# A change to a kernel

A Trainium2 kernel in Tile for eight cores. Each change is traced through the code before it is run; then its result is given, and at the end why.

## The inputs

From the reference program:

~~~python
D_MODEL = 1024
BATCH = 1
SEQ = 256
DEPTH = 1
DEC_BATCH = 1
DEC_SEQ = 256
PAST_LEN = 128
H_GDN = 8
DK_GDN = 128
DV_GDN = 128
W_GDN = H_GDN * DV_GDN
CONV_K = 5
CHUNK = 64
H_MLA = 8
Q_LORA = 384
KV_LORA = 256
D_NOPE = 128
D_ROPE = 64
D_V_MLA = 128
W_MLA = H_MLA * D_V_MLA
ROPE_THETA = 10000.0
Q_BLOCK = 128
H_MEM = 4
D_MEM = 128
W_MEM = H_MEM * D_MEM
N_MEM = 256
N_BRANCH = 3
EPS = 1e-6
W_QKV = H_GDN * (2 * DK_GDN + DV_GDN)
SPLIT_SIZES = (W_QKV, 4 * H_GDN, W_GDN, Q_LORA, KV_LORA + D_ROPE, W_MLA, W_MEM, W_MEM, N_BRANCH * D_MODEL)
D_IN = sum(SPLIT_SIZES)
kernel_name = "hybrid_gdn_mla_memory_encoder"
_drawn_inputs = setup_float32
def setup_float32(seed: int = 0) -> dict:
    key = jax.random.key(0)
    ks = jax.random.split(key, 24)
    f32 = jnp.float32
    def nrm(k, shape, fan_in):
        return jax.random.normal(k, shape, f32) * fan_in ** -0.5
    def gain(k, shape):
        return 1.0 + 0.02 * jax.random.normal(k, shape, f32)
    dt = jnp.exp(jax.random.uniform(ks[6], (DEPTH, 2, H_GDN), f32, math.log(1e-3), math.log(0.1)))
    return {
        "x_prompt": jax.random.normal(ks[0], (BATCH, SEQ, D_MODEL), f32),
        "x_sample": jax.random.normal(ks[1], (DEC_BATCH, DEC_SEQ, D_MODEL), f32),
        "mem_prompt": jax.random.normal(ks[2], (BATCH, N_MEM, D_MODEL), f32),
        "mem_sample": jax.random.normal(ks[3], (DEC_BATCH, N_MEM, D_MODEL), f32),
        "attn_norm_gain": gain(ks[4], (DEPTH, D_MODEL)),
        "w_in": nrm(ks[5], (DEPTH, D_MODEL, D_IN), D_MODEL),
        "conv_w": nrm(ks[7], (DEPTH, CONV_K, W_QKV), CONV_K),
        "a_log": jnp.log(jax.random.uniform(ks[8], (DEPTH, 2, H_GDN), f32, 1.0, 16.0)),
        "dt_bias": dt + jnp.log(-jnp.expm1(-dt)),
        "gdn_norm_gain": gain(ks[9], (DEPTH, DV_GDN)),
        "q_norm_gain": gain(ks[10], (DEPTH, Q_LORA)),
        "w_q_up": nrm(ks[11], (DEPTH, Q_LORA, H_MLA * (D_NOPE + D_ROPE)), Q_LORA),
        "kv_norm_gain": gain(ks[12], (DEPTH, KV_LORA)),
        "w_kv_up": nrm(ks[13], (DEPTH, KV_LORA, H_MLA * (D_NOPE + D_V_MLA)), KV_LORA),
        "mem_norm_gain": gain(ks[14], (DEPTH, D_MODEL)),
        "w_mem_kv": nrm(ks[15], (DEPTH, D_MODEL, 2 * W_MEM), D_MODEL),
        "w_br_gdn": nrm(ks[16], (DEPTH, W_GDN, D_MODEL), W_GDN),
        "w_br_mla": nrm(ks[17], (DEPTH, W_MLA, D_MODEL), W_MLA),
        "w_br_mem": nrm(ks[18], (DEPTH, W_MEM, D_MODEL), W_MEM),
        "w_out": nrm(ks[19], (DEPTH, D_MODEL, D_MODEL), D_MODEL),
        "final_norm_gain": gain(ks[20], (D_MODEL,)),
    }
def setup_float32(seed=0):
    import zlib
    import numpy as np
    out = dict(_drawn_inputs(seed))
    spreads = {}
    factors = {'attn_norm_gain': 5.648,
     'gdn_norm_gain': 8.0,
     'q_norm_gain': 8.0,
     'kv_norm_gain': 8.0,
     'mem_norm_gain': 8.0,
     'final_norm_gain': 2.947}
    for name, (base, spread) in spreads.items():
        noise = np.random.default_rng([zlib.crc32(name.encode()), seed]).standard_normal(out[name].shape)
        drawn = base * np.exp(spread * noise) if base else spread * noise
        out[name] = __import__('jax').numpy.asarray(drawn.astype(out[name].dtype))
    for name, factor in factors.items():
        out[name] = (out[name] * factor).astype(out[name].dtype)
    return out
def setup_inputs():
    return {k: jnp.asarray(v).astype(jnp.bfloat16) for k, v in setup_float32(0).items()}
~~~

## The kernel

This version passes the check below. Parts that the changes do not touch are left out, as marked.

~~~python
from contextlib import ExitStack
import numpy as np
import ml_dtypes
import concourse.bass as bass
from concourse import mybir
AF = mybir.ActivationFunctionType
OP = mybir.AluOpType
BF = mybir.dt.bfloat16
F16 = mybir.dt.float16
F32 = mybir.dt.float32
U8 = mybir.dt.uint8
RG = [list(range(8))]
EPS = 1e-6
# ... lines 14 to 22 left out
def _consts():
# ... lines 24 to 33 left out
    masks = np.zeros((128, 2, 7, 128), np.uint8)
    for n, b in enumerate([1, 2, 4, 8, 16, 32, 64]):
        low = (k // (2 * b) == c // (2 * b)) & ((k // b) % 2 == 1) & ((c // b) % 2 == 0)
        masks[:, 0, n] = low
        masks[:, 1, n] = low.T
# ... lines 39 to 44 left out
    return cb, masks.reshape(128, 14 * 128), tok, np.ascontiguousarray(qcs)
def kernel(tc, ins, outs):
# ... lines 47 to 50 left out
    tok_d = nc.inline_tensor(tok_np, name="kc_tok")
    qcs_d = nc.inline_tensor(qcs_np, name="kc_qcs")
    pid = nc.sync.partition_id()
    pid_v = nc.vector.partition_id()
    pid_t = nc.tensor.partition_id()
    w_in = ins["w_in"][0]
    SYNC = mybir.DependencyInfo(mybir.DependencyClass.Sync, mybir.DependencyReason.SCHED_ONLY)
    NOSYNC = mybir.DependencyInfo(mybir.DependencyClass.NoSync, mybir.DependencyReason.SCHED_ONLY)
# ... lines 59 to 66 stand in the diff
            return sb.tile(shape, dt, name=name, tag=tag, bufs=bufs)
        def PS(name, dt=F32):
            return pc.tile([128, 512] if dt == F32 else [128, 1024], dt, name=name, tag="ps")
        def PF(name, dt=F32):
            return pf_.tile([128, 512] if dt == F32 else [128, 1024], dt, name=name, tag="pf")
        hist = []
        tanhs = []
        def load(out, in_, dep=None):
# ... lines 75 to 79 left out
            hist.append(d)
            return d
        def wcols(name, src, n, off, nk=8, tag=None, dep=None):
            t = S([128, nk, n], BF, name, tag, 1)
            load(t[:], src[:, off].rearrange("(k p) c -> p k c", p=128), dep)
            return t
        def dcol(base, width=128):
            return bass.ds(pid * width + base, width)
        def flat2(ap):
            return ap.rearrange("p s t -> p (s t)")
        xa = [S([128, 1024], BF, f"xa{t}", f"xa{t}", 1) for t in range(4)]
        memx = S([64, 1024], BF, "memx")
# ... lines 92 to 110 stand in the diff
        nc.scalar.dma_start(out=rows[21:22, :], in_=ins["gdn_norm_gain"][:, :])
# ... lines 112 to 117 stand in the diff
        wq = wcols("wq", w_in, 128, dcol(0), tag="wA1")
        wv = wcols("wv", w_in, 128, dcol(2048), tag="wA2")
# ... lines 120 to 131 stand in the diff
        qcs = S([128, 256], F32, "qcs")
        load(qcs[:], qcs_d[:, :])
        wqm = wcols("wqm", w_in, 128, bass.ds((pid // 2) * 128 + 5856, 128))
        wze = wcols("wze", w_in, 128, bass.ds((pid // 2) * 128 + 6368, 128))
        wmk = wcols("wmk", ins["w_mem_kv"][0], 128, bass.ds((pid // 2) * 128, 128))
        wmv = wcols("wmv", ins["w_mem_kv"][0], 128, bass.ds((pid // 2) * 128 + 512, 128))
        ident = cb[:, 0, :]
# ... lines 139 to 143 left out
        nc.vector.memset(epst[:, 0:1], EPS)
# ... lines 145 to 147 left out
        mhalf = S([128, 2], F32, "mhalf")
        nc.vector.memset(mhalf[:], -0.5)
        xpad = []
        for t in range(3):
            xp = S([128, 2, 260], BF, f"xpad{t}")
            nc.vector.memset(xp[:, :, 0:2], 0.0)
            nc.vector.memset(xp[:, :, 258:260], 0.0)
            xpad.append(xp)
        junk = S([128, 512], BF, "junk")
        junkv = S([128, 512], BF, "junkv")
        id16 = S([128, 128], F16, "id16")
        cols = S([128, 37], F32, "cols")
        hT = S([128, 8, 2, 256], F16, "hT")
        psab = PF("psab")
        ssx = [S([128, 4], F32, f"ssx{t}") for t in range(4)]
        xg = [S([128, 512], F16, f"xg{t}", f"T{t // 2}{t % 2}", 2) for t in range(4)]
        dg = [S([128, 128], F16, f"dg{t}") for t in range(4)]
        phs = {}
        def st_sq(t):
# ... lines 167 to 173 stand in the diff
            nc.scalar.activation(ssx[t][:, 0:1], ssx[t][:, 3:4], AF.Exp, scale=-0.5)
            nc.vector.tensor_scalar(dg[t][:], id16[:], ssx[t][:, 0:1], None, op0=OP.mult)
            for hf in range(2):
                ph = PS(f"ph{t}{hf}")
                ph4 = ph[:].rearrange("p (k t) -> p k t", k=4)
                for k in range(4):
                    src = xa[t][:, k * 128:(k + 1) * 128] if hf == 0 else xg[t][:, k * 128:(k + 1) * 128]
                    nc.tensor.matmul(ph4[:, k, :], src, dg[t][:], start=True, stop=True)
                phs[t, hf] = ph4
        def st_ev(t):
            for hf in range(2):
                dst = hT[:, 4 * hf:4 * hf + 4, t // 2, (t % 2) * 128:(t % 2 + 1) * 128]
                if hf == 0:
                    nc.vector.tensor_tensor(dst, phs[t, 0], cols[:, 0:4].unsqueeze(2).to_broadcast([128, 4, 128]), op=OP.mult)
                else:
                    nc.scalar.copy(dst, phs[t, 1])
        def st_ab(t):
            for k in range(8):
                nc.tensor.matmul(psab[:, t * 32:(t + 1) * 32],
                                 hT[:, k, t // 2, (t % 2) * 128:(t % 2 + 1) * 128], wab[:, k, :],
                                 start=(k == 0), stop=(k == 7))
        st_sq(0)
        nc.vector.tensor_copy(id16[:], ident)
        st_sq(1)
        st_rs(0)
        psr = PS("psr", BF)
        nc.tensor.transpose(psr[:, 0:8], rows[0:8, :], ident[0:8, 0:8])
        nc.vector.tensor_copy(cols[:, 0:8], psr[:, 0:8])
        st_sq(2)
        st_rs(1)
# ... lines 204 to 215 stand in the diff
                    for k in range(8):
                        nc.tensor.matmul(ps[:, s * 256:(s + 1) * 256], w[:, k, :], hT[:, k, s, :], start=(k == 0), stop=(k == 7))
            else:
                for k in range(8):
                    nc.tensor.matmul(ps[:], w[:, k, :], flat2(hT[:, k, :, :]), start=(k == 0), stop=(k == 7))
        def projg(w, ps):
            for k in range(8):
                nc.tensor.matmul(ps[:], w[:, k, :], flat2(hT[:, k, :, :]), start=(k == 0), stop=(k == 7))
                if k % 4 == 3:
                    yield
# ... lines 226 to 241 stand in the diff
                n = 5 * t + j
                (nc.vector if t == 1 else nc.gpsimd).tensor_scalar(diag[:, n, :], ident, cols[:, 22 + n:23 + n], None, op0=OP.mult)
        Vb = [[[S([128, 2, 128], BF, f"V{l}{d}{s}") for s in range(2)] for d in range(2)] for l in range(7)]
        W1 = [[S([128, 2, 128], BF, f"W1{d}{s}") for s in range(2)] for d in range(2)]
        idb = ident.unsqueeze(1).to_broadcast([128, 2, 128])
# ... lines 247 to 264 stand in the diff
        ab16 = ab[:].rearrange("p t w -> p (t w)")
        nc.vector.scalar_tensor_tensor(aab[:], ab16, -1.0, ab16, op0=OP.mult, op1=OP.max)
        nc.scalar.activation(aab[:], aab[:], AF.Exp, scale=-1.0)
        ln_ab = nc.scalar.activation(aab[:], aab[:], AF.Ln, scale=1.0, bias=1.0)
        sp = S([128, 4, 4], F32, "sp")
# ... lines 270 to 278 stand in the diff
                nc.tensor.matmul(p2[:], diag[:, 5 * t + j, :], xpad[t][:, :, j:j + 256], start=(j == 0), stop=(j == 4))
            th = S([128, 512], F32, f"th{t}", "th", 2)
# ... lines 281 to 286 stand in the diff
        pq = PS("pq")
# ... lines 288 to 296 stand in the diff
            nc.tensor.matmul(psg[:, t0 * 2:t0 * 2 + 1], tri[0], gpos[:, t0, 0:1], start=True, stop=True)
            nc.tensor.matmul(psg[:, t1 * 2:t1 * 2 + 1], tri[0], gpos[:, t1, 0:1], start=True, stop=False)
            nc.tensor.matmul(psg[:, t1 * 2:t1 * 2 + 1], ones, gpos[:, t0, 0:1], start=False, stop=True)
            nc.tensor.matmul(psg[:, t1 * 2 + 1:t1 * 2 + 2], tri[1], gpos[:, t1, 1:2], start=True, stop=True)
            nc.tensor.matmul(psg[:, t0 * 2 + 1:t0 * 2 + 2], tri[1], gpos[:, t0, 1:2], start=True, stop=False)
            nc.tensor.matmul(psg[:, t0 * 2 + 1:t0 * 2 + 2], ones, gpos[:, t1, 1:2], start=False, stop=True)
        gcol = S([128, 8], F32, "gcol")
        nc.vector.tensor_copy(gcol[:], psg[:, 0:8])
        D = [[None, None], [None, None]]
        def decay(d, s):
            t0, t1 = 2 * s, 2 * s + 1
            g0 = gpos[:, t0, d:d + 1].to_broadcast([128, 128])
            g1 = gpos[:, t1, d:d + 1].to_broadcast([128, 128])
            pd = PS(f"pd{d}{s}")
            ga, gb = (g0, g1) if d == 0 else (g1, g0)
# ... lines 312 to 315 left out
            nc.tensor.matmul(sl(fa), ident, big[d], start=False, stop=True)
            nc.tensor.matmul(sl(1), ga, ones, start=True, stop=False)
            nc.tensor.matmul(sl(1), gb, tri[d], start=False, stop=True)
            nc.tensor.matmul(sl(fb), ga, ones, start=True, stop=False)
            nc.tensor.matmul(sl(fb), gb, tri[d], start=False, stop=False)
            nc.tensor.matmul(sl(fb), ident, big[d], start=False, stop=True)
            Dt = S([128, 3, 128], BF, f"D{d}{s}")
# ... lines 323 to 334 stand in the diff
            for j in range(2):
# ... lines 336 to 346 stand in the diff
            nc.tensor.matmul(psk[:, t:t + 1], sqk[:, t * 128:(t + 1) * 128], ones[:, 0:1], start=True, stop=True)
# ... lines 348 to 356 stand in the diff
        nc.vector.reciprocal(rk2[:], ssk[:])
        sqs = S([128, 4], F32, "sqs")
        nc.gpsimd.tensor_tensor(sqs[:], ssk[:], half[:], op=OP.pow)
        nbp = S([128, 4, 2], F32, "nbp")
        nc.vector.scalar_tensor_tensor(nbp[:], beta[:], -1.0, rk2[:].unsqueeze(2).to_broadcast([128, 4, 2]), op0=OP.mult, op1=OP.mult)
        NT = [S([128, 2, 3, 128], BF, f"NT{d}") for d in range(2)]
# ... lines 363 to 375 stand in the diff
        def pscore(s):
            nc.scalar.copy(Qb[s][:].rearrange("p a b -> p (a b)"), psA["Q", s][:])
            for d in range(2):
                a, n = (0, 0) if d == 0 else (2, 1)
                nc.gpsimd.tensor_tensor(PT[d][:, s, n:n + 2, :], Qb[s][:, a:a + 2, :], D[d][s][:, n:n + 2, :], op=OP.mult)
                a, n = (3, 2) if d == 0 else (0, 0)
                nc.gpsimd.tensor_tensor(PT[d][:, s, n, :], Qb[s][:, a, :], D[d][s][:, n, :], op=OP.mult)
# ... lines 383 to 390 left out
                        dst[:, :, s, :].rearrange("p k (r t) -> p k r t", r=8),
                        src[:, :, s * 32:(s + 1) * 32], remote_sem=recv, repeat="R p k t -> S p k R t")
                cc.wait_inc(recv, inc, acquire=[dst[:]])
        def gather(dst, src, pat="R p f -> S p R f"):
            with tc.collective(replica_groups=RG, shared_outs=[dst[:]], sems=1) as cc:
# ... lines 396 to 433 stand in the diff
        def mem_own():
            sm_ = S([64, 2], F32, "ssm")
            for hf in range(2):
                nc.scalar.activation(junk[0:64, :], memx[:, hf * 512:(hf + 1) * 512], AF.Square, accum_out=sm_[:, hf:hf + 1])
            s1 = S([64, 2], F32, "ssm1")
            nc.vector.tensor_tensor(s1[:, 0:1], sm_[:, 0:1], sm_[:, 1:2], op=OP.add)
            nc.vector.tensor_scalar(s1[:, 1:2], s1[:, 0:1], 1.0 / 1024, EPS, op0=OP.mult, op1=OP.add)
            rm = S([64, 1], F32, "rm")
            nc.gpsimd.tensor_tensor(rm[:], s1[:, 1:2], mhalf[0:64, 0:1], op=OP.pow)
            dgm = S([64, 64], F16, "dgm")
            nc.vector.tensor_scalar(dgm[:], id16[0:64, 0:64], rm[:, 0:1], None, op0=OP.mult)
            yield
            pm = PF("pmem")
            pm8 = pm[:].rearrange("p (k t) -> p k t", k=8)
            for k in range(8):
                nc.tensor.matmul(pm8[:, k, :], memx[:, k * 128:(k + 1) * 128], dgm[:], start=True, stop=True)
# ... lines 450 to 456 stand in the diff
        xm = S([128, 512], BF, "xm", "xa1", 1)
        fg = S([128, 512], BF, "fg", "xa0", 1)
        for h in range(2):
            hs = slice(512 * h, 512 * h + 512)
            nc.sync.dma_start(out=xm[64 * h:64 * h + 32, :], in_=ins["x_prompt"][0, bass.ds(pid * 32, 32), hs])
            nc.sync.dma_start(out=xm[64 * h + 32:64 * h + 64, :], in_=ins["x_sample"][0, bass.ds(pid * 32, 32), hs])
            nc.sync.dma_start(out=fg[64 * h:64 * h + 64, :], in_=ins["final_norm_gain"][hs].unsqueeze(0).to_broadcast([64, 512]))
        wout = wcols("wout", ins["w_out"][0], 1024, slice(0, 1024))
        def p4(ps):
            return ps[:].rearrange("p (a b) -> p a b", a=4)
        def silu2(ps, name):
            th = S([128, 512], F32, name + "t", "th", 2)
            tanhs.append(nc.scalar.activation(th[:], ps[:], AF.Tanh, scale=0.5))
            o = S([128, 512], BF, name)
            nc.vector.scalar_tensor_tensor(o[:], th[:], 1.0, ps[:], op0=OP.add, op1=OP.mult)
# ... lines 472 to 474 left out
        for i in range(4):
            o, c = 64 * (i // 2), 64 * (i % 2)
            nc.vector.tensor_copy(pair[o:o + 64, c:c + 64], ident[o:o + 64, o:o + 64])
# ... lines 478 to 484 left out
        def f_z():
            ps = PF("pzg")
            yield from projg(wzg, ps)
            zg0 = silu2(ps, "zg0")
            nc.vector.tensor_scalar(ggh[:], cols[:, 21:22], -0.5, None, op0=OP.mult)
            nc.vector.tensor_scalar(zg[:], zg0[:], ggh[:, 0:1], None, op0=OP.mult)
            ps = PF("pzm")
            yield from projg(wzm, ps)
            R["zm"] = silu2(ps, "zm")
        def f_gate(b):
            ps = PF(f"pg{b}")
            yield from projg(wg[b], ps)
            tanhs.append(nc.scalar.activation(tg[b][:], ps[:], AF.Tanh, scale=0.5))
        def softmax(ps, scale, name):
            mx = S([128, 2], F32, name + "m")
            nc.vector.reduce_max(mx[:], ps[:].rearrange("p (a b) -> p a b", a=2), axis=mybir.AxisListType.X)
            nb = S([128, 2], F32, name + "n")
            nc.vector.tensor_scalar(nb[:], mx[:], -scale, None, op0=OP.mult)
            sm = S([128, 2], F32, name + "s")
            p = S([128, 2, 256], BF, name + "p")
            for t in range(2):
                nc.scalar.activation(p[:, t, :], ps[:, t * 256:(t + 1) * 256], AF.Exp, scale=scale, bias=nb[:, t:t + 1], accum_out=sm[:, t:t + 1])
# ... lines 507 to 512 left out
        def transp(p, name):
            pst_ = PF(name + "P", BF)
            for kk in range(2):
                for t in range(2):
                    nc.tensor.transpose(pst_[:, kk * 256 + t * 128:kk * 256 + (t + 1) * 128], p[:, t, kk * 128:(kk + 1) * 128], ident)
# ... lines 518 to 520 left out
        def lt(k):
            return flat2(latT[:, k, :, :])
        def f_mla_up():
            nc.vector.tensor_copy(wqup[:, :, 192:224], wqup[:, :, 160:192])
            nc.vector.tensor_copy(wqup[:, :, 224:256], wqup[:, :, 128:160])
            qn, qp, kn = S([128, 512], F16, "qn"), S([128, 512], F16, "qp"), S([128, 512], F16, "kn")
            vm = S([128, 4, 128], BF, "vm")
            pkn = PF("pkn")
            for k in range(2):
                nc.tensor.matmul(pkn[:], wkvup[:, k, 0:128], lt(3 + k), start=(k == 0), stop=(k == 1))
            nc.scalar.copy(kn[:], pkn[:])
            pqn = PF("pqn")
            for k in range(3):
                nc.tensor.matmul(pqn[:], wqup[:, k, 0:128], lt(k), start=(k == 0), stop=(k == 2))
            nc.scalar.copy(qn[:], pqn[:])
            yield
            pqp = PF("pqp")
            for k in range(3):
                nc.tensor.matmul(pqp[:], wqup[:, k, 128:256], lt(k), start=(k == 0), stop=(k == 2))
            nc.vector.tensor_tensor(qp[:].rearrange("p (s t) -> p s t", s=2), pqp[:].rearrange("p (s t) -> p s t", s=2),
                                    qcs[:].unsqueeze(1).to_broadcast([128, 2, 256]), op=OP.mult)
            pvm = PF("pvm")
# ... lines 543 to 548 left out
            yield
        def f_score(s):
            pss = PF(f"pss{s}")
            for t in range(2):
                o = pss[:, t * 256:(t + 1) * 256]
                qs = slice(s * 256 + t * 128, s * 256 + (t + 1) * 128)
# ... lines 555 to 557 left out
            yield
        def f_pt(s):
            R[f"pT{s}"] = transp(R[f"p{s}"], f"sm{s}")
            yield
        def f_om():
            pom = PF("pom")
# ... lines 564 to 569 left out
            yield
        def f_qx():
            pqm, pze = PF("pqm"), PF("pze")
            for k in range(8):
                nc.tensor.matmul(pqm[:, 0:256], wqm[:, k, :], hT[:, k, bass.ds(sel_t, 1), :], start=(k == 0), stop=(k == 7))
            qx = S([128, 256], F16, "qx")
            nc.scalar.copy(qx[:], pqm[:, 0:256])
            yield
            for k in range(8):
                nc.tensor.matmul(pze[:, 0:256], wze[:, k, :], hT[:, k, bass.ds(sel_t, 1), :], start=(k == 0), stop=(k == 7))
            zet = S([128, 256], F32, "zet")
            tanhs.append(nc.scalar.activation(zet[:], pze[:, 0:256], AF.Tanh, scale=0.5))
            ze = S([128, 256], BF, "ze")
            nc.vector.scalar_tensor_tensor(ze[:], zet[:], 1.0, pze[:, 0:256], op0=OP.add, op1=OP.mult)
            R.update(qx=qx, ze=ze)
            yield
        def f_kx():
            pmk, pmv = PF("pmk"), PF("pmv")
            for k in range(8):
                nc.tensor.matmul(pmk[:, 0:256], wmk[:, k, :], memT[:, k, bass.ds(sel_t, 1), :], start=(k == 0), stop=(k == 7))
            kx, vx = S([128, 256], F16, "kx"), S([128, 2, 128], BF, "vx")
            nc.scalar.copy(kx[:], pmk[:, 0:256])
            yield
            for t in range(2):
                for k in range(8):
                    nc.tensor.matmul(pmv[:, t * 128:(t + 1) * 128],
                                     memT[:, k, bass.ds(sel_t, 1), t * 128:(t + 1) * 128].rearrange("p a b -> p (a b)"), wmv[:, k, :],
                                     start=(k == 0), stop=(k == 7))
            nc.vector.tensor_copy(vx[:].rearrange("p a b -> p (a b)"), pmv[:, 0:256])
            R.update(kx=kx, vx=vx)
            yield
        def f_sx():
            psx = PF("psx")
# ... lines 603 to 605 left out
            yield
        def f_oe():
            pTx = transp(R["px"], "smx")
            yield
            poe = PF("poe")
# ... lines 611 to 615 left out
            yield
        def f_br():
            pbm = PF("pbm")
            for r in range(8):
                nc.tensor.matmul(pbm[:], wbm[:, r, :], oma[:, r, :], start=(r == 0), stop=(r == 7))
                if r == 3:
                    yield
            m1 = S([128, 512], F32, "m1", "mf", 3)
            nc.vector.scalar_tensor_tensor(m1[:], tg[1][:], 1.0, pbm[:], op0=OP.add, op1=OP.mult)
            yield
            pbe = PF("pbe")
            for s in range(2):
                for m in range(4):
                    nc.tensor.matmul(pbe[:, s * 256:(s + 1) * 256], wbe[:, m, :], oea[:, 2 * m + s, :], start=(m == 0), stop=(m == 3))
            m2 = S([128, 512], F32, "m2", "mf", 3)
            nc.vector.scalar_tensor_tensor(m2[:], tg[2][:], 1.0, pbe[:], op0=OP.add, op1=OP.mult)
            nc.vector.tensor_tensor(m12[:], m1[:], m2[:], op=OP.add)
            yield
# ... lines 634 to 673 stand in the diff
                pu = PS(f"pu{l}{d}{s}")
                for j in range(2):
# ... lines 676 to 686 stand in the diff
                pt = PS(f"pt{l}{d}{s}")
                TTo = TTc[s, d]
                for j in range(2):
                    nc.tensor.matmul(p2(pt, 0)[:, j, :], V[:, j, :], TTo[:, j, :], start=True, stop=True)
                if l < 6:
                    for j in range(2):
                        nc.tensor.matmul(p2(pt, 1)[:, j, :], TTo[:, j, :], V[:, j, :], start=True, stop=True)
                    n = S([128, 2, 2, 128], BF, f"T{l}{d}{s}", f"T{d}{s}", 2)
                    nc.scalar.copy(n[:].rearrange("p a b c -> p (a b c)"), pt[:])
                    TTc[s, d], Tc[s, d] = n[:, 0], n[:, 1]
                else:
                    n = S([128, 2, 128], BF, f"T{l}{d}{s}")
                    if d == 0:
                        nc.scalar.copy(n[:], p2(pt))
                    else:
                        nc.vector.tensor_copy(n[:], p2(pt))
                    TTc[s, d] = n
# ... lines 704 to 712 stand in the diff
                    nc.tensor.transpose(psv4[:, t, :], vT[:, t * 128:(t + 1) * 128], ident)
                sqh = S([128, 4], F32, "sqh")
# ... lines 715 to 721 stand in the diff
            py = PS(f"py{d}")
            for s in range(2):
                nc.tensor.matmul(py[:, s * 128:(s + 1) * 128], TTc[s, d][:, a, :], vt[:, 2 * s + a, :], start=True, stop=True)
            ya[d] = S([128, 2, 128], BF, f"ya{d}")
            nc.vector.tensor_tensor(ya[d][:], p2(py), nbp[:, a:4:2, d:d + 1].to_broadcast([128, 2, 128]), op=OP.mult)
        F(1)
        rb = {}
        for d in range(2):
            a, b = (0, 1) if d == 0 else (1, 0)
            pr = PS(f"pr{d}")
            for s in range(2):
                nc.tensor.matmul(pr[:, s * 128:(s + 1) * 128], NT[d][:, s, 1, :], ya[d][:, s, :], start=True, stop=True)
            rb[d] = S([128, 2, 128], BF, f"rb{d}")
            nc.vector.tensor_tensor(rb[d][:], p2(pr), vt[:, b:4:2, :], op=OP.add)
        F(1)
        for d in range(2):
            a, b = (0, 1) if d == 0 else (1, 0)
            py2 = PS(f"py2{d}")
            for s in range(2):
                nc.tensor.matmul(py2[:, s * 128:(s + 1) * 128], TTc[s, d][:, b, :], rb[d][:, s, :], start=True, stop=True)
            yb[d] = S([128, 2, 128], BF, f"yb{d}")
            for s in range(2):
                nc.scalar.activation(yb[d][:, s, :], p2(py2)[:, s, :], AF.Copy, scale=nbp[:, 2 * s + b, d:d + 1])
        F(1)
        poT = PS("poT")
        pso = PS("pso")
# ... lines 748 to 757 left out
        nc.scalar.activation(sqo[:], poT[:], AF.Square)
        nc.tensor.matmul(pso[:], cb[:, 6, :], sqq[:], start=True, stop=False)
        F(2)
# ... lines 761 to 765 left out
        li = nc.scalar.activation(lno[:], pso[:], AF.Ln, scale=1.0, bias=epst[:, 1:2])
        after(li, pre, NOSYNC)
        rno = S([128, 512], BF, "rno")
        nc.scalar.activation(rno[:], lno[:], AF.Exp, scale=-0.5)
# ... lines 770 to 775 left out
        F(100)
# ... lines 777 to 779 left out
        pbg = PS("pbg")
# ... lines 781 to 783 left out
        nc.vector.scalar_tensor_tensor(m0[:], tg[0][:], 1.0, pbg[:], op0=OP.add, op1=OP.mult)
        mg = S([128, 2, 8, 32], BF, "mg")
        nc.vector.tensor_tensor(mg[:].rearrange("p s r t -> p (s r t)"), m0[:], m12[:], op=OP.add)
# ... lines 787 to 793 left out
        pf = PS("pf")
# ... lines 795 to 800 left out
        nc.vector.scalar_tensor_tensor(y[:], pf[:], 0.5, xm[:], op0=OP.mult, op1=OP.add)
        nc.scalar.activation(junk[:], y[:], AF.Square, accum_out=ssy[:])
        pss_ = PS("pssy")
# ... lines 804 to 806 left out
        nc.scalar.activation(lny[:], pss_[:, 0:1], AF.Ln, scale=1.0 / 1024, bias=epst[:, 0:1])
        nc.scalar.activation(ry[:], lny[:], AF.Exp, scale=-0.5)
# ... lines 809 to 817 left out
~~~

## The check

Each version is built for the chip and then run in the instruction-level simulator with its race detector on. The run must end, and the outputs must be finite and agree with the reference within bounds. A version can fail by a data race, a semaphore race, a deadlock, NaN or inf, wrong values, a read of memory that it has not written, or a refusal by the build. The simulator fills memory that was never written with NaN and refuses most reads of bytes that still belong to an earlier tile. Tile gives a tile its slot at its first write; tiles of one tag take their slots in the order in which the code first writes them, while other ready work may be reordered; a deadlock over slots is found when the kernel is built.

## Change 1, to the kernel above

~~~diff
--- before.py
+++ after.py
@@ -59,8 +59,9 @@
     ET = mybir.EngineType
     def after(a, b, how=SYNC):
         tc.add_manual_dep(a.ins, b.ins.name, how, reason="order")
-    with tc.sbuf_pool(name="sb", bufs=1) as sb, tc.psum_pool(name="psc", bufs=5) as pc, tc.psum_pool(name="psf", bufs=3) as pf_, ExitStack() as order:
-        order.enter_context(tc.manual_schedule(engines={ET.PE, ET.SP, ET.Activation, ET.DVE}))
+    with tc.sbuf_pool(name="sb", bufs=1) as sb, tc.psum_pool(name="psc", bufs=5) as pc, tc.psum_pool(name="psf", bufs=3) as pf_, \
+            tc.manual_schedule(engines={ET.PE, ET.SP}), ExitStack() as order:
+        order.enter_context(tc.manual_schedule(engines={ET.Activation, ET.DVE}))
         def S(shape, dt, name, tag=None, bufs=None):
             if tag is None:
                 return sb.tile(shape, dt, name=name)
@@ -92,19 +93,18 @@
         cb = S([128, 8, 128], BF, "cb")
         rows = S([37, 128], BF, "rows")
         gsm = S([128, 2, 2], BF, "gsm")
-        tokt = S([64, 128], F32, "tokt")
+        tokt = S([128, 128], F32, "tokt")
         nc.scalar.preload_act_table_set(LN_EXP)
         cbr = cb_d[:, :].rearrange("p (a b) -> p a b", b=128)
         gb = S([128, 512], BF, "gb")
-        nc.scalar.dma_start(out=rows[0:8, :], in_=ins["attn_norm_gain"][0].rearrange("(a b) -> a b", b=128))
-        nc.scalar.dma_start(out=gb[:], in_=ins["attn_norm_gain"][:, 512:1024].to_broadcast([128, 512]))
         nc.sync.dma_start(out=xa[0][:], in_=ins["x_prompt"][0, 0:128, :])
+        nc.sync.dma_start(out=gb[:], in_=ins["attn_norm_gain"][:, 512:1024].to_broadcast([128, 512]))
         nc.sync.dma_start(out=cb[:, 0:1, :], in_=cbr[:, 0:1, :])
         nc.sync.dma_start(out=xa[1][:], in_=ins["x_prompt"][0, 128:256, :])
+        nc.sync.dma_start(out=rows[0:8, :], in_=ins["attn_norm_gain"][0].rearrange("(a b) -> a b", b=128))
         nc.sync.dma_start(out=xa[2][:], in_=ins["x_sample"][0, 0:128, :])
         nc.sync.dma_start(out=xa[3][:], in_=ins["x_sample"][0, 128:256, :])
         wk = wcols("wk", w_in, 128, dcol(1024), tag="wA0")
-        wab = wcols("wab", w_in, 32, slice(3072, 3104))
         nc.scalar.dma_start(out=rows[8:16, :], in_=ins["mem_norm_gain"][0].rearrange("(a b) -> a b", b=128))
         nc.scalar.dma_start(out=rows[16:19, :], in_=ins["q_norm_gain"][0].rearrange("(a b) -> a b", b=128))
         nc.scalar.dma_start(out=rows[19:21, :], in_=ins["kv_norm_gain"][0].rearrange("(a b) -> a b", b=128))
@@ -112,6 +112,7 @@
         for t in range(3):
             nc.sync.dma_start(out=rows[22 + 5 * t:27 + 5 * t, :],
                               in_=ins["conv_w"][0][:, bass.ds(pid * 128 + t * 1024, 128)])
+        wab = wcols("wab", w_in, 32, slice(3072, 3104))
         nc.sync.dma_start(out=gsm[:, 0, :], in_=ins["a_log"][:, :, :].rearrange("a b c -> a (b c)").to_broadcast([128, 2]))
         nc.sync.dma_start(out=gsm[:, 1, :], in_=ins["dt_bias"][:, :, :].rearrange("a b c -> a (b c)").to_broadcast([128, 2]))
         load(cb[:, 1:8, :], cbr[:, 1:8, :])
@@ -120,12 +121,13 @@
         masks = S([128, 2, 7, 128], U8, "masks")
         load(masks[:], mk_d[:, :].rearrange("p (d l c) -> p d l c", d=2, l=7))
         wlat = wcols("wlat", w_in, 704, slice(4128, 4832), tag="big")
-        nc.sync.dma_start(out=tokt[0:32, :], in_=tok_d[bass.ds(pid * 32, 32), :])
-        nc.sync.dma_start(out=tokt[32:64, :], in_=tok_d[bass.ds(pid * 32, 32), :])
+        nc.sync.dma_start(out=tokt[64:96, :], in_=tok_d[bass.ds(pid * 32, 32), :])
+        nc.sync.dma_start(out=tokt[96:128, :], in_=tok_d[bass.ds(pid * 32, 32), :])
         nc.sync.dma_start(out=memx[0:32, :], in_=ins["mem_prompt"][0])
         nc.sync.dma_start(out=memx[32:64, :], in_=ins["mem_sample"][0])
         wzg = wcols("wzg", w_in, 128, dcol(3104))
         wzm = wcols("wzm", w_in, 128, dcol(4832))
+        wg = [wcols(f"wg{b}", w_in, 128, dcol(6880 + 1024 * b), tag=f"wA{b}") for b in range(3)]
         wqup = S([128, 3, 256], BF, "wqup")
         load(wqup[:, :, 0:192], ins["w_q_up"][0][:, bass.ds(pid * 192, 192)].rearrange("(k p) c -> p k c", p=128))
         wkvup = wcols("wkvup", ins["w_kv_up"][0], 256, dcol(0, 256), nk=2)
@@ -167,7 +169,7 @@
             nc.scalar.activation(junk[:], xa[t][:, 0:512], AF.Square, accum_out=ssx[t][:, 0:1])
             nc.vector.tensor_tensor_reduce(out=junkv[:], in0=xa[t][:, 512:1024], in1=xa[t][:, 512:1024], scale=1.0, scalar=0.0,
                                            op0=OP.mult, op1=OP.add, accum_out=ssx[t][:, 1:2])
-            nc.gpsimd.tensor_tensor(xg[t][:], xa[t][:, 512:1024], gb[:], op=OP.mult)
+            (nc.gpsimd if t < 3 else nc.vector).tensor_tensor(xg[t][:], xa[t][:, 512:1024], gb[:], op=OP.mult)
             nc.vector.tensor_tensor(ssx[t][:, 2:3], ssx[t][:, 0:1], ssx[t][:, 1:2], op=OP.add)
         def st_rs(t):
             nc.scalar.activation(ssx[t][:, 3:4], ssx[t][:, 2:3], AF.Ln, scale=1.0 / 1024, bias=epst[:, 0:1])
@@ -204,12 +206,12 @@
         st_ev(0)
         st_sq(3)
         st_rs(2)
+        st_ab(0)
         st_ev(1)
         st_rs(3)
+        st_ab(1)
         st_ev(2)
         st_ev(3)
-        order.close()
-        order.enter_context(tc.manual_schedule(engines={ET.PE, ET.SP}))
         def proj(w, ps, by_seq=False):
             if by_seq:
                 for s in range(2):
@@ -226,16 +228,6 @@
         psr2 = PF("psr2", BF)
         nc.tensor.transpose(psr2[:, 0:37], rows[:], ident[0:37, 0:37])
         nc.vector.tensor_copy(cols[:, 8:37], psr2[:, 8:37])
-        pk = PS("pk")
-        st_ab(0)
-        st_ab(1)
-        for s in range(2):
-            for k in range(8):
-                nc.tensor.matmul(pk[:, s * 256:(s + 1) * 256], wk[:, k, :], hT[:, k, s, :], start=(k == 0), stop=(k == 7))
-            nc.scalar.copy(xpad[1][:, s, 2:258], pk[:, s * 256:(s + 1) * 256])
-            if s == 0:
-                st_ab(2)
-                st_ab(3)
         diag = S([128, 15, 128], BF, "diag", "dgo", 1)
         for t in (1, 0, 2):
             for j in range(5):
@@ -247,18 +239,24 @@
         for l in range(7):
             for d in range(2):
                 for s in range(2):
-                    (nc.gpsimd if l > 0 else nc.vector).tensor_copy(Vb[l][d][s][:], idb)
+                    nc.gpsimd.tensor_copy(Vb[l][d][s][:], idb)
                     if l == 0:
-                        nc.vector.tensor_copy(W1[d][s][:], idb)
-        hown = S([128, 8, 2, 32], F16, "hown")
-        nc.vector.tensor_copy(hown[:], hT[:, :, :, bass.ds(pid_v * 32, 32)])
+                        nc.gpsimd.tensor_copy(W1[d][s][:], idb)
+        gsf = S([128, 2, 2], F32, "gsf")
+        nc.vector.tensor_copy(gsf[:], gsm[:])
+        nc.scalar.activation(gsf[:, 0, :], gsm[:, 0, :], AF.Exp)
+        pk = PS("pk")
+        for k in range(8):
+            nc.tensor.matmul(pk[:, 0:256], wk[:, k, :], hT[:, k, 0, :], start=(k == 0), stop=(k == 7))
+        nc.scalar.copy(xpad[1][:, 0, 2:258], pk[:, 0:256])
+        st_ab(2)
+        st_ab(3)
+        for k in range(8):
+            nc.tensor.matmul(pk[:, 256:512], wk[:, k, :], hT[:, k, 1, :], start=(k == 0), stop=(k == 7))
         ab = S([128, 4, 4], F32, "ab")
         nc.vector.tensor_copy(
             ab[:].unsqueeze(3),
             psab[:, 0:128].rearrange("p (t w h) -> p t w h", t=4, h=8)[:, :, :, bass.ds(pid_v, 1)])
-        gsf = S([128, 2, 2], F32, "gsf")
-        nc.vector.tensor_copy(gsf[:], gsm[:])
-        nc.scalar.activation(gsf[:, 0, :], gsm[:, 0, :], AF.Exp)
         nc.vector.tensor_tensor(ab[:, :, 0:2], ab[:, :, 0:2], gsf[:, 1, :].unsqueeze(1).to_broadcast([128, 4, 2]), op=OP.add)
         nc.vector.tensor_scalar(ab[:, :, 2:4], ab[:, :, 2:4], -1.0, None, op0=OP.mult)
         aab = S([128, 16], F32, "aab")
@@ -270,9 +268,13 @@
         nc.vector.scalar_tensor_tensor(sp[:].rearrange("p t w -> p (t w)"), ab16, 0.0, aab[:], op0=OP.max, op1=OP.add)
         gpos = S([128, 4, 2], BF, "gpos")
         nc.vector.tensor_tensor(gpos[:], sp[:, :, 0:2], gsf[:, 0, :].unsqueeze(1).to_broadcast([128, 4, 2]), op=OP.mult)
+        nc.scalar.copy(xpad[1][:, 1, 2:258], pk[:, 256:512])
+        hown = S([128, 8, 2, 32], F16, "hown")
+        nc.vector.tensor_copy(hown[:], hT[:, :, :, bass.ds(pid_v * 32, 32)])
         beta = S([128, 4, 2], F32, "beta")
         nc.scalar.activation(beta[:], sp[:, :, 2:4], AF.Exp, scale=-1.0)
         act = [None] * 3
+        sl_in = {}
         def conv(t):
             p2 = PS(f"cv{t}")
             for j in range(5):
@@ -281,6 +283,9 @@
             i = nc.scalar.activation(th[:], p2[:], AF.Tanh, scale=0.5)
             after(i, ln_ab, NOSYNC)
             tanhs.append(i)
+            sl_in[t] = (th, p2)
+        def silu(t):
+            th, p2 = sl_in[t]
             o = S([128, 512], BF, f"sil{t}")
             nc.vector.scalar_tensor_tensor(o[:], th[:], 1.0, p2[:], op0=OP.add, op1=OP.mult)
             act[t] = o
@@ -288,9 +293,6 @@
         for k in range(4):
             nc.tensor.matmul(pq[:], wq[:, k, :], flat2(hT[:, k, :, :]), start=(k == 0), stop=False)
         conv(1)
-        for k in range(4, 8):
-            nc.tensor.matmul(pq[:], wq[:, k, :], flat2(hT[:, k, :, :]), start=False, stop=(k == 7))
-        nc.scalar.copy(xpad[0][:, :, 2:258], pq[:].rearrange("p (s t) -> p s t", s=2))
         psg = PS("psg")
         for s in range(2):
             t0, t1 = 2 * s, 2 * s + 1
@@ -323,12 +325,19 @@
             lo = 0 if d == 0 else 1
             ca = gcol[:, (t0 if d == 0 else t1) * 2 + d:(t0 if d == 0 else t1) * 2 + d + 1]
             cbb = gcol[:, (t1 if d == 0 else t0) * 2 + d:(t1 if d == 0 else t0) * 2 + d + 1]
+            D[d][s] = Dt
             nc.scalar.activation(Dt[:, lo:lo + 2, :].rearrange("p a b -> p (a b)"), pd[:, lo * 128:(lo + 2) * 128], AF.Exp, scale=-1.0, bias=ca)
             nc.scalar.activation(Dt[:, fb, :], sl(fb), AF.Exp, scale=-1.0, bias=cbb)
             D[d][s] = Dt
         decay(0, 0)
         decay(1, 0)
+        silu(1)
         kT = act[1]
+        sqk = S([128, 512], BF, "sqk")
+        nc.vector.tensor_tensor(sqk[:], kT[:], kT[:], op=OP.mult)
+        for k in range(4, 8):
+            nc.tensor.matmul(pq[:], wq[:, k, :], flat2(hT[:, k, :, :]), start=False, stop=(k == 7))
+        nc.scalar.copy(xpad[0][:, :, 2:258], pq[:].rearrange("p (s t) -> p s t", s=2))
         psA = {}
         def gram(s, rhs, nm):
             ps = PS(f"ps{nm}{s}")
@@ -336,11 +345,6 @@
                 nc.tensor.matmul(ps[:, j * 256:(j + 1) * 256], kT[:, s * 256 + j * 128:s * 256 + (j + 1) * 128],
                                  rhs[:, s * 256:(s + 1) * 256], start=True, stop=True)
             psA[nm, s] = ps
-        sqk = S([128, 512], BF, "sqk")
-        nc.vector.tensor_tensor(sqk[:], kT[:], kT[:], op=OP.mult)
-        pv = PS("pv")
-        for k in range(4):
-            nc.tensor.matmul(pv[:], wv[:, k, :], flat2(hT[:, k, :, :]), start=(k == 0), stop=False)
         gram(0, kT, "A")
         psk = PS("psk")
         for t in range(4):
@@ -348,9 +352,6 @@
         decay(0, 1)
         decay(1, 1)
         gram(1, kT, "A")
-        for k in range(4, 8):
-            nc.tensor.matmul(pv[:], wv[:, k, :], flat2(hT[:, k, :, :]), start=False, stop=(k == 7))
-        nc.scalar.copy(xpad[2][:, :, 2:258], pv[:].rearrange("p (s t) -> p s t", s=2))
         ssk = S([128, 4], F32, "ssk")
         nc.vector.tensor_scalar(ssk[:], psk[:, 0:4], 4e-6, None, op0=OP.add)
         rk2 = S([128, 4], F32, "rk2")
@@ -363,13 +364,36 @@
         PT = [S([128, 2, 3, 128], BF, f"PT{d}") for d in range(2)]
         Ab = [S([128, 256], BF, f"Ab{s}") for s in range(2)]
         Qb = [S([128, 4, 128], BF, f"Qb{s}") for s in range(2)]
+        def blk(d, s, j):
+            return NT[d][:, s, 2 * j, :]
+        def msk(d, l):
+            return masks[:, d, l, :].unsqueeze(1).to_broadcast([128, 2, 128])
+        def p2(ps, h=0):
+            return ps[:, h * 256:(h + 1) * 256].rearrange("p (a b) -> p a b", a=2)
+        pipes = [(s, d) for s in range(2) for d in range(2)]
+        Tc, TTc = {}, {}
+        pv = PS("pv")
         for s in range(2):
             for d in range(2):
                 for j in range(2):
                     nc.vector.scalar_tensor_tensor(
                         NT[d][:, s, 2 * j, :], psA["A", s][:, 384 * j:384 * j + 128], nbp[:, 2 * s + j, d:d + 1],
                         D[d][s][:, 2 * j, :], op0=OP.mult, op1=OP.mult)
+            for k in range(4 * s, 4 * s + 4):
+                nc.tensor.matmul(pv[:], wv[:, k, :], flat2(hT[:, k, :, :]), start=(k == 0), stop=(k == 7))
+            pus = []
+            for d in range(2):
+                pu = PS(f"pu0{d}{s}")
+                for j in range(2):
+                    nc.tensor.matmul(p2(pu)[:, j, :], blk(d, s, j), ident, start=True, stop=True)
+                pus.append(pu)
+            for d in range(2):
+                nc.vector.copy_predicated(W1[d][s][:], msk(1 - d, 0), NT[d][:, s, 0:3:2, :])
+                nc.vector.copy_predicated(Vb[0][d][s][:], msk(d, 0), p2(pus[d]))
+                Tc[s, d], TTc[s, d] = Vb[0][d][s], W1[d][s]
             nc.scalar.copy(Ab[s][:], psA["A", s][:, 128:384])
+        nc.scalar.copy(xpad[2][:, :, 2:258], pv[:].rearrange("p (s t) -> p s t", s=2))
+        order.close()
         def offdiag(s):
             for d in range(2):
                 nc.gpsimd.tensor_tensor(NT[d][:, s, 1, :], Ab[s][:, d * 128:(d + 1) * 128], D[d][s][:, 1, :], op=OP.mult)
@@ -396,38 +420,40 @@
                 (recv,) = cc.sems
                 inc = cc.remote_dma_broadcast_einops(dst[:], src, remote_sem=recv, repeat=pat)
                 cc.wait_inc(recv, inc, acquire=[dst[:]])
-        psc = PF("psc")
-        pskv = PF("pskv")
-        for k in range(8):
-            nc.tensor.matmul(psc[0:64, 0:384], flat2(hown[:, k, :, :]), wlat[:, k, 0:384], start=(k == 0), stop=(k == 7))
-        conv(0)
-        for k in range(8):
-            nc.tensor.matmul(pskv[0:64, 0:320], flat2(hown[:, k, :, :]), wlat[:, k, 384:704], start=(k == 0), stop=(k == 7))
-        sql = S([64, 2], F32, "sql")
-        nc.scalar.activation(junk[0:64, 0:384], psc[0:64, 0:384], AF.Square, accum_out=sql[:, 0:1])
-        nc.scalar.activation(junk[0:64, 0:256], pskv[0:64, 0:256], AF.Square, scale=(384.0 / 256.0) ** 0.5, accum_out=sql[:, 1:2])
-        sqe = S([64, 2], F32, "sqe")
-        nc.vector.tensor_scalar(sqe[:], sql[:], 1.0 / 384.0, EPS, op0=OP.mult, op1=OP.add)
-        rl = S([64, 2], F32, "rl")
-        nc.gpsimd.tensor_tensor(rl[:], sqe[:], mhalf[0:64, :], op=OP.pow)
-        lat = S([64, 768], F16, "lat")
-        nc.scalar.activation(lat[:, 0:384], psc[0:64, 0:384], AF.Copy, scale=rl[:, 0:1])
-        nc.scalar.activation(lat[:, 384:640], pskv[0:64, 0:256], AF.Copy, scale=rl[:, 1:2])
-        kr = S([64, 2, 64], F32, "kr")
-        nc.vector.tensor_tensor(kr[:, 0, :], pskv[0:64, 256:320], tokt[:, 0:64], op=OP.mult)
-        nc.vector.tensor_tensor(kr[:, 1, 0:32], pskv[0:64, 288:320], tokt[:, 64:96], op=OP.mult)
-        nc.vector.tensor_tensor(kr[:, 1, 32:64], pskv[0:64, 256:288], tokt[:, 96:128], op=OP.mult)
-        for j in range(2):
-            nc.vector.tensor_tensor(lat[:, 640 + 64 * j:704 + 64 * j], kr[:, 0, :], kr[:, 1, :], op=OP.add)
+        lat = S([128, 384], F16, "lat")
+        kpe = S([128, 128], F16, "kpe")
         latT = S([128, 6, 2, 256], F16, "latT")
         memT = S([128, 8, 2, 256], F16, "memT", "g8", 1)
         lown = S([128, 6, 64], F16, "lown")
         mown = S([128, 8, 64], F16, "mown")
+        def lat_head():
+            psl = PF("psl")
+            for k in range(8):
+                nc.tensor.matmul(psl[0:64, 0:384], flat2(hown[:, k, :, :]), wlat[:, k, 0:384], start=(k == 0), stop=(k == 7))
+                nc.tensor.matmul(psl[64:128, 0:320], flat2(hown[:, k, :, :]), wlat[:, k, 384:704], start=(k == 0), stop=(k == 7))
+            sql = S([128, 2], F32, "sql")
+            lo, hi = slice(0, 64), slice(64, 128)
+            nc.scalar.activation(junk[lo, 0:384], psl[lo, 0:384], AF.Square, accum_out=sql[lo, 0:1])
+            nc.scalar.activation(junk[hi, 0:256], psl[hi, 0:256], AF.Square, scale=(384.0 / 256.0) ** 0.5, accum_out=sql[hi, 0:1])
+            nc.vector.tensor_scalar(sql[:, 1:2], sql[:, 0:1], 1.0 / 384.0, EPS, op0=OP.mult, op1=OP.add)
+            rl = S([128, 1], F32, "rl")
+            nc.gpsimd.tensor_tensor(rl[:], sql[:, 1:2], mhalf[:, 0:1], op=OP.pow)
+            kr = S([128, 2, 64], F32, "kr")
+            nc.vector.tensor_tensor(kr[hi, 0, :], psl[hi, 256:320], tokt[hi, 0:64], op=OP.mult)
+            nc.vector.tensor_tensor(kr[hi, 1, 0:32], psl[hi, 288:320], tokt[hi, 64:96], op=OP.mult)
+            nc.vector.tensor_tensor(kr[hi, 1, 32:64], psl[hi, 256:288], tokt[hi, 96:128], op=OP.mult)
+            nc.vector.tensor_tensor(kpe[hi, :].rearrange("p (a b) -> p a b", a=2), kr[hi, 0:1, :].to_broadcast([64, 2, 64]),
+                                    kr[hi, 1:2, :].to_broadcast([64, 2, 64]), op=OP.add)
+            nc.scalar.activation(lat[lo, :], psl[lo, 0:384], AF.Copy, scale=rl[lo, 0:1])
+            nc.scalar.activation(lat[hi, 0:256], psl[hi, 0:256], AF.Copy, scale=rl[hi, 0:1])
         def lat_tail():
             pslt = PF("pslt", F16)
             pslt6 = pslt[:, 0:384].rearrange("p (k t) -> p k t", k=6)
-            for k in range(6):
-                nc.tensor.transpose(pslt6[:, k, :], lat[:, k * 128:(k + 1) * 128], id16[0:64, 0:64])
+            for k in range(3):
+                nc.tensor.transpose(pslt6[:, k, :], lat[0:64, k * 128:(k + 1) * 128], id16[0:64, 0:64])
+            for k in range(2):
+                nc.tensor.transpose(pslt6[:, 3 + k, :], lat[64:128, k * 128:(k + 1) * 128], id16[64:128, 64:128])
+            nc.tensor.transpose(pslt6[:, 5, :], kpe[64:128, :], id16[64:128, 64:128])
             nc.vector.tensor_tensor(lown[:, 0:5, :], pslt6[:, 0:5, :], cols[:, 16:21].unsqueeze(2).to_broadcast([128, 5, 64]), op=OP.mult)
             nc.vector.tensor_copy(lown[:, 5, :], pslt6[:, 5, :])
             gather_tok(latT, lown)
@@ -450,7 +476,6 @@
             nc.vector.tensor_tensor(mown[:], pm8, cols[:, 8:16].unsqueeze(2).to_broadcast([128, 8, 64]), op=OP.mult)
             gather_tok(memT, mown)
             yield
-        wg = [wcols(f"wg{b}", w_in, 128, dcol(6880 + 1024 * b), tag=f"wA{b}") for b in range(3)]
         wbm = wcols("wbm", ins["w_br_mla"][0], 128, dcol(0))
         wbe = wcols("wbe", ins["w_br_mem"][0], 128, dcol(0), nk=4)
         wbg = wcols("wbg", ins["w_br_gdn"][0], 128, dcol(0))
@@ -634,40 +659,26 @@
         def chain():
             yield from mem_own()
             yield from f_z()
-            yield from f_qx()
+            yield from f_gate(1)
+            yield from f_gate(2)
             yield from f_mla_up()
             yield from f_score(0)
             yield from f_score(1)
-            yield from f_kx()
+            yield from f_gate(0)
             yield from f_pt(0)
             yield from f_pt(1)
+            yield from f_qx()
             yield from f_om()
+            yield from f_kx()
             yield from f_sx()
-            yield from f_gate(1)
             yield from f_oe()
-            yield from f_gate(2)
-            yield from f_gate(0)
             yield from f_br()
         fillers = chain()
         def F(n=1):
             for _ in range(n):
                 next(fillers, None)
-        def blk(d, s, j):
-            return NT[d][:, s, 2 * j, :]
-        def msk(d, l):
-            return masks[:, d, l, :].unsqueeze(1).to_broadcast([128, 2, 128])
-        def p2(ps, h=0):
-            return ps[:, h * 256:(h + 1) * 256].rearrange("p (a b) -> p a b", a=2)
-        pipes = [(s, d) for s in range(2) for d in range(2)]
-        Tc, TTc = {}, {}
-        for (s, d) in pipes:
-            pu = PS(f"pu0{d}{s}")
-            for j in range(2):
-                nc.tensor.matmul(p2(pu)[:, j, :], blk(d, s, j), ident, start=True, stop=True)
-            nc.vector.copy_predicated(Vb[0][d][s][:], msk(d, 0), p2(pu))
-            nc.vector.copy_predicated(W1[d][s][:], msk(1 - d, 0), NT[d][:, s, 0:3:2, :])
-            Tc[s, d], TTc[s, d] = Vb[0][d][s], W1[d][s]
-        lat_tail()
+        conv(0)
+        silu(0)
         qT = None
         for l in range(1, 7):
             for (s, d) in pipes:
@@ -676,11 +687,15 @@
                     nc.tensor.matmul(p2(pu)[:, j, :], blk(d, s, j), Tc[s, d][:, j, :], start=True, stop=True)
                 nc.vector.copy_predicated(Vb[l][d][s][:], msk(d, l), p2(pu))
             if l == 1:
-                conv(2)
-                qT, vT = act[0], act[2]
+                lat_head()
+                qT = act[0]
                 sqq = S([128, 512], BF, "sqq")
                 nc.gpsimd.tensor_tensor(sqq[:], qT[:], qT[:], op=OP.mult)
-            if l > 1:
+            elif l == 2:
+                conv(2)
+                silu(2)
+                vT = act[2]
+            else:
                 F(1)
             for (s, d) in pipes:
                 V = Vb[l][d][s]
@@ -704,9 +719,10 @@
             if l == 1:
                 gram(0, qT, "Q")
                 pscore(0)
-            if l == 2:
                 gram(1, qT, "Q")
                 pscore(1)
+                lat_tail()
+            if l == 2:
                 psv = PS("psv", BF)
                 psv4 = psv[:, 0:512].rearrange("p (a b) -> p a b", a=4)
                 for t in range(4):
@@ -715,7 +731,7 @@
                 nc.vector.tensor_scalar(sqh[:], sqs[:], 0.5, None, op0=OP.mult)
                 vt = S([128, 4, 128], BF, "vt")
                 nc.vector.tensor_tensor(vt[:], psv4, sqh[:].unsqueeze(2).to_broadcast([128, 4, 128]), op=OP.mult)
-            F(1)
+            F(2)
         ya, yb = {}, {}
         for d in range(2):
             a, b = (0, 1) if d == 0 else (1, 0)
~~~

### Trace

1. Hunks, in order.
- Scheduling: PE and SP get an outer `manual_schedule`; Activation and DVE get an inner one, ended by `order.close()`.
- `tokt` becomes `[128, 128]`; the `gb` and `rows[0:8]` loads go to SP; `wab` loads later.
- `tokt` is filled at partitions 64:128; the `wg` loads (tags wA0..wA2, one slot each) move ahead of `wqup`.
- `xg[3]` moves to DVE; `st_ab(0)` and `st_ab(1)` move into the opening.
- `pk`, the `gsf`/`ab` chain and `hown` are reordered; the `Vb`/`W1` fills go to gpsimd.
- `conv` is split into `conv` and `silu`; `pq`, `pv` and `sqk` move.
- Level 0 (`pu0..`) moves into the NT loop.
- `psc` and `pskv` become one tile `psl`, halves at partitions 0 and 64; `lat` is `[128, 384]`, with a new `kpe`.
- `lat_tail` transposes from partitions 0:64 and 64:128 into `pslt`.
- Filler order, the place of the grams and the F counts change.

2. Opening "ps" slots (5). Can PE, in order, wait on itself? First writes: ph00, ph01, psr, ph10, ph11 fill five. ph20 takes psr's slot after the `cols[:, 0:8]` copy. ph21 and ph30 take ph00 and ph01 after `st_ev(0)`, and ph31 takes ph10 after `st_ev(1)`. DVE order is dg0, cols, sq2, dg1, ev0, sq3, dg2, ev1, dg3, so each evacuation stands before the `dg` that its reuser needs. `st_ab(0)` needs only ev0 and `wab`. `nc.vector.tensor_tensor(... xa[t][:, 512:1024], gb[:])` reads a `gb` loaded second on SP. No cycle.

3. `pk` half by half. The second `pk[:, 256:512]` group has its own start after the first group has ended, so the cleared bits lose no partial sum. The ACT copy of the first half shares the bank with PE's second half, and Tile serializes same-bank accesses of two engines. ACT order: gsf Exp, copy 0, aab Exp, Ln, copy 1, beta Exp, Tanh. DVE supplies `aab` and then `sp` without needing a later ACT item. Closed.

4. Middle "ps" slots: pk, pq, cv1, psg, pd00, then pd10. pd10 takes pk's slot after copy 1. `gram(0, kT, "A")` takes psg's slot after `gcol`, which stands ahead of `silu(1)` on DVE. psk, pd01, pd11 and A1 follow slots freed by D exponentials, `silu(1)` and the pq copy, all earlier on their queues. The pq group stays open across other banks only, so no start flag clears its bits.

5. Level 0. Live: A0, A1, pv. pu000 and pu010 take the other two slots once psk, pd01 and pd11 are read. On DVE, NT for s=0, then two predicated copies per d, frees both pu tiles; the next pair reuses them. `Ab[0]` frees A0. pv's k runs 0..3 at s=0 and 4..7 at s=1, start at 0 and stop at 7. `W1` and `Vb[0]` are filled by gpsimd before the predicated writes, and those dependencies are tracked. `p2` inside `conv` is local, so the outer function is not shadowed. Closed.

6. wg0 waits for the pk matmuls, wg1 for pq, wg2 for pv's last matmul. Does any of those need an SP load queued behind `wg`? They and PE's earlier work read `cb`, `masks`, `wab`, `gsm`, `rows`, `wk`, `wq` and `wv`, all queued before. `wlat` is also earlier. `wout`, tagged "big", waits for `lat_head`, whose inputs are earlier too. No cycle in the printed lines. Lines 75 to 79 of `load` are left out.

7. `psl`, two open groups in one bank. `psl[0:64, 0:384]` touches quadrants 0 and 1; `psl[64:128, 0:320]` touches 2 and 3. The Trainium skill on PSUM says that a starting matmul clears bits only in the quadrants it writes, so the interleaved groups are independent on trn2. Both have K=128, hence one row tile and two column tiles; different column tiles may write one bank at once. Closed for `psl`.

8. `lat_head` values. `sql[lo, 0:1]` and `sql[hi, 0:1]` cover all 128 rows before the `tensor_scalar`. The 384/256 factor makes the hi mean sum/256. `tokt[hi]` is loaded. `kpe[hi]` gets kr0+kr1 twice through the broadcast, as the old j loop did. DVE's two SBUF inputs both start at partition 64. `lat[hi, 256:384]` and `kpe[0:64]` are never written; the tail reads `lat[64:128]` only for k in 0..1 and `kpe[64:128]`, so nothing unwritten is read.

9. `lat_tail` values. `id16[64:128, 64:128]` is a diagonal block of the identity, so the transposes are numerically right. Slots 0..2 come from lo, 3..4 from hi, 5 from `kpe`: 6 × 64 F16 columns, 768 bytes, one bank.

10. `lat_tail` row placement. The first three transposes read `lat[0:64, ...]`: K=64 on array rows 0..63. The next, `nc.tensor.transpose(pslt6[:, 3 + k, :], lat[64:128, ...], id16[64:128, 64:128])`, reads partitions 64..127, so array rows 64..127. Both write partitions 0..127 of the same `pslt` bank. Does anything order k=2 of lo against k=0 of hi? They are adjacent on PE and neither reads the other's result. Tile gives two TensorE instructions queue order only, which is not sufficient across row tiles. Issue order does not settle it: the Trainium skill on TensorE says that matmuls in distinct row groups run concurrently, starts about 4 ns apart, and the skill's PSUM page says that different row tiles may not access one bank at the same time, with `PSUM_COLLISION` measured for such writes. The columns are disjoint, but the rule is by bank and quadrant, and all four quadrants are shared. In the old code all six transposes read `lat[:, ...]` on rows 0..63 with `id16[0:64, 0:64]`, one row tile. This suspicion does not close.

11. Loop and fillers. At l=1: `lat_head`, `sqq`, the pt tiles, both Q grams, `lat_tail`, F(2). `vT` is set at l=2 before `psv` reads it. In the chain, `f_score` precedes `f_pt`, then `f_om`; `f_qx` and `f_kx` precede `f_sx`; gates 1 and 2 precede `f_br`; gate 0 is drained before m0. The latT gather still precedes the mem gather. PF tiles psab, psr2, psl, pslt, pmem follow released slots, since `ab`, the cols copy and the lat reads need no later PE item. Closed.

12. Weighing. Slots, loads and values close in the printed lines. Whether nested `manual_schedule` contexts add up is not shown, so no verdict rests on it. The fault left is in `lat_tail`: writes from row tiles 0 and 64 into one PSUM bank, back to back with no wait. It is reached in level 1 on every schedule, because PE keeps program order. The forecast is a PSUM bank conflict; the doubt is whether the detector treats adjacent transposes on one engine as concurrent.

Verdict before the run: it fails with a data race (chance of passing: 36 in 100).

### Result

The version failed with a data race.

~~~text
concourse.bass_interp.WorkerRaceCondition: Worker process crashed during simulation: 1 (exit code 1), 2 (exit code 1), 3 (exit code 1), 4 (exit code 1), 5 (exit code 1), 6 (exit code 1), 7 (exit code 1), 8 (exit code 1)
Worker 1 raised bass_rust.PsumBankConflict: PSUM bank conflict (core 0): PE WRITE(pslt_738) and the earlier PE WRITE(pslt_738) both use PSUM bank 7, partitions 0-31, and nothing orders them: the earlier instruction is PE instruction #422 and engine PE is only synchronized with PE instructions through #392. PSUM collision: two Tensor Engine matmuls from different row tiles (stationary operands at SBUF partitions 0 and 64, tiling mode 64x128) write the same PSUM bank quadrant (partitions 0-127 and 0-127) without ordering. The PE array runs different row tiles of one tiling mode concurrently; on  [cut]
Prior Instruction I-741 :  PE Matmult out=[dt.float16@pslt_738_set+128:[[1024, 128], [1, 64]]] in=[dt.float16@id16_199_set:[[128, 64], [1, 64]], dt.float16@lat_601_set+256:[[384, 64], [1, 128]]] start_tensor_calc=True stop_tensor_calc=True is_transpose=True tile_size=(64, 128) tile_position=(0, 0) ldweights=False  layer=timed_kernel
Current Instruction I-742 :  PE Matmult out=[dt.float16@pslt_738_set+192:[[1024, 128], [1, 64]]] in=[dt.float16@id16_199_set+8256:[[128, 64], [1, 64]], dt.float16@lat_601_set+24576:[[384, 64], [1, 128]]] start_tensor_calc=True stop_tensor_calc=True is_transpose=True tile_size=(64, 128) tile_position=(64, 0) ldweights=False  layer=timed_kernel
Prior Instruction Traceback:
File "kernel.py", line 724, in kernel
lat_tail()
File "kernel.py", line 453, in lat_tail
nc.tensor.transpose(pslt6[:, k, :], lat[0:64, k * 128:(k + 1) * 128], id16[0:64, 0:64])
~~~

## Trying a fix

Step 10 found this fault. I-741 is the lo transpose at k=2, tile position (0, 0), and I-742 the hi transpose at k=0, position (64, 0). Both write `pslt_738`, bank 7, unordered. One PSUM tile per row tile supplies the separation while keeping the split `lat`.

~~~diff
--- before.py
+++ after.py
@@ -449,12 +449,15 @@
         def lat_tail():
             pslt = PF("pslt", F16)
-            pslt6 = pslt[:, 0:384].rearrange("p (k t) -> p k t", k=6)
+            pslt3 = pslt[:, 0:192].rearrange("p (k t) -> p k t", k=3)
+            pslh = PF("pslh", F16)
+            pslh3 = pslh[:, 0:192].rearrange("p (k t) -> p k t", k=3)
             for k in range(3):
-                nc.tensor.transpose(pslt6[:, k, :], lat[0:64, k * 128:(k + 1) * 128], id16[0:64, 0:64])
+                nc.tensor.transpose(pslt3[:, k, :], lat[0:64, k * 128:(k + 1) * 128], id16[0:64, 0:64])
             for k in range(2):
-                nc.tensor.transpose(pslt6[:, 3 + k, :], lat[64:128, k * 128:(k + 1) * 128], id16[64:128, 64:128])
-            nc.tensor.transpose(pslt6[:, 5, :], kpe[64:128, :], id16[64:128, 64:128])
-            nc.vector.tensor_tensor(lown[:, 0:5, :], pslt6[:, 0:5, :], cols[:, 16:21].unsqueeze(2).to_broadcast([128, 5, 64]), op=OP.mult)
-            nc.vector.tensor_copy(lown[:, 5, :], pslt6[:, 5, :])
+                nc.tensor.transpose(pslh3[:, k, :], lat[64:128, k * 128:(k + 1) * 128], id16[64:128, 64:128])
+            nc.tensor.transpose(pslh3[:, 2, :], kpe[64:128, :], id16[64:128, 64:128])
+            nc.vector.tensor_tensor(lown[:, 0:3, :], pslt3, cols[:, 16:19].unsqueeze(2).to_broadcast([128, 3, 64]), op=OP.mult)
+            nc.vector.tensor_tensor(lown[:, 3:5, :], pslh3[:, 0:2, :], cols[:, 19:21].unsqueeze(2).to_broadcast([128, 2, 64]), op=OP.mult)
+            nc.vector.tensor_copy(lown[:, 5, :], pslh3[:, 2, :])
             gather_tok(latT, lown)
         def mem_own():
~~~

Each bank now receives transposes from one row tile only, so no pair in `lat_tail` can collide. The tag "pf" has three slots: `psab`, `psr2` and `psl` are read by then, so `pslt` and `pslh` both fit and `pmem` can follow. Gains 16:19 and 19:21 still meet their blocks. The main risk is a second fault in the reordered fillers and gathers, which the first message hid. Chance of passing: 77 in 100.

The patched version passed the check.

The pass bears out the cause and shows no second fault behind it; it was not run on a chip. The patch cures the fault: transposes at row positions 0 and 64 now write different banks, and no wait between them is needed. It keeps the split `lat` and `kpe`, and gives up one more "pf" slot while `pslh` lives, plus a third DVE evacuation. No other printed place shows the slip.

## Why change 1 failed

The deciding rule, stated by the message and by the Trainium skill on PSUM, is that different row tiles of one tiling mode must not write one bank quadrant unordered; disjoint columns do not help. Before the change `lat` had 64 rows, so a single row tile served every transpose into the bank, and queue order was enough.

A chip would likely be harmed: the skill records error 1004 at four or more fp32 columns per matmul, and silently wrong sums at one or two, for two such writes. This kernel's F16 transposes were not run there.

The trace in hindsight. The forecast was right, and step 10 decided it. The 768 bytes of step 9 recount: 6 × 64 × 2.

The result settles the closing doubt of step 12: the detector does treat adjacent transposes on one engine as concurrent when they come from different row tiles of one tiling mode.

Step 6 rested partly on the left-out body of `load`. Step 12 left the nested `manual_schedule` contexts open; the build went past them and the patched version keeps them. One statement of step 6 is false: `wout` is not tagged "big". The printed `wout = wcols("wout", ins["w_out"][0], 1024, slice(0, 1024))` passes no tag, so it does not take the slot of `wlat` and does not wait for `lat_head` over it. That removes a wait, so the step's finding of no cycle is not weakened.

To carry over. When a change puts the SBUF operands of TensorE instructions on different row tiles, such as partitions 0:64 and 64:128, check that no two row tiles of one tiling mode write the same PSUM bank and quadrant without a wait or an explicit drain, even in disjoint columns.
